# A change to a kernel

A Trainium2 kernel in raw Bass. Each change is traced through the code before it is run; then its result is given, and at the end why.

## The inputs

From the reference program:

~~~python
D_MODEL = 1024
BATCH = 1
SEQ = 256
DEPTH = 2
D_FF = 2816
NORM_EPS = 1e-6
LRU_WIDTH = 512
LRU_HEADS = 8
LRU_HEAD_DIM = LRU_WIDTH // LRU_HEADS
LRU_CONV_WIDTH = 4
LRU_C = 8.0
MLA_HEADS = 8
QK_NOPE_DIM = 64
QK_ROPE_DIM = 32
V_HEAD_DIM = 64
Q_LORA_RANK = 384
KV_LORA_RANK = 256
ROPE_THETA = 10000.0
Q_BLOCK = 128
CONV_CH = 512
CONV_WIDTH = 31
N_BRANCH = 3
IN_A = 2 * LRU_WIDTH
IN_B = Q_LORA_RANK + KV_LORA_RANK + QK_ROPE_DIM
IN_C = 2 * CONV_CH
IN_G = N_BRANCH * D_MODEL
D_IN = IN_A + IN_B + IN_C + IN_G
MAX_POS_OFFSET = 4096
N_HEADS = 16
HEAD_DIM = 64
ATTN_WIDTH = N_HEADS * HEAD_DIM
DILATED_PATTERNS = ((128, 1), (512, 4), (2048, 16))
N_GROUPS = len(DILATED_PATTERNS)
FOX_Q_BLOCK = 128
ROT_DIM = HEAD_DIM // 4
ROPE_THETA_2 = 500000.0
D_FF_2 = -(-8 * D_MODEL // (3 * 256)) * 256
RMS_EPS = 1e-6
NEG_INF = -1e30
N_MIXERS = 2
N_A_LAYERS = (DEPTH + 1) // 2
N_B_LAYERS = DEPTH // 2
_drawn_inputs = setup_inputs
def setup_inputs(seed=0):
    out = dict(first_inputs(seed))
    for name, value in second_inputs(seed + 1).items():
        if name != "x":
            out[name + "_2"] = value
    return out
def setup_inputs(seed=0):
    import zlib
    import numpy as np
    out = dict(_drawn_inputs(seed))
    spreads = {}
    factors = {'ffn1_norm': 3.658,
     'mix_norm': 2.968,
     'lru_b_gate': 8.0,
     'q_norm': 8.0,
     'kv_norm': 8.0,
     'conv_ln_g': 3.847,
     'conv_ln_b': 3.898,
     'ffn2_norm': 4.258,
     'a_norm_2': 6.989,
     'b_norm_2': 6.551,
     'ffn_norm_2': 2.667,
     'final_norm_2': 2.667}
    for name, (base, spread) in spreads.items():
        noise = np.random.default_rng([zlib.crc32(name.encode()), seed]).standard_normal(out[name].shape)
        drawn = base * np.exp(spread * noise) if base else spread * noise
        out[name] = __import__('jax').numpy.asarray(drawn.astype(out[name].dtype))
    for name, factor in factors.items():
        out[name] = (out[name] * factor).astype(out[name].dtype)
    return out
~~~

## The kernel

This version passes the check below. Parts that the changes do not touch are left out, as marked.

~~~python
from contextlib import ExitStack
import numpy as np
import concourse.bass as bass
from concourse import mybir
F32, F32R, BF16, I32 = mybir.dt.float32, mybir.dt.float32r, mybir.dt.bfloat16, mybir.dt.int32
ACT, ALU = mybir.ActivationFunctionType, mybir.AluOpType
AX = mybir.AxisListType.X
P = 128
S, D, DEPTH = 256, 1024, 2
RB = S // P
KT = D // P
FF = 2816
UNITS = FF // 256
W = 512
# ... lines 15 to 18 left out
HD, NH, GROUPS, ROT = 64, 16, 3, 16
# ... lines 20 to 29 left out
PAIRS = NH // 2
CHUNKS_OF_PAIR = [(t, g) for t in "qkv" for g in range(GROUPS)]
# ... lines 32 to 35 left out
def dil_run(u, kinds):
    at = [n for n, c in enumerate(dil_chunks(u)) if c[1] in kinds]
# ... lines 38 to 54 left out
FOX_TURNS = (NORM_TURNS + [(f"{qk}{n}", "act" if n % 2 == 0 else "dve") for qk in "qk" for n in range(8)]
             + [(f"o{n}", "split") for n in range(4)])
MIX_UNITS = [("glu", 2, "act"), ("val", 2, "act"), ("pa0", 2, "act"), ("pa1", 2, "act"), ("pb0", 2, "dve"), ("pb1", 1, "dve"),
             ("g00", 2, "dve"), ("uq0", 1, "act"), ("uq1", 1, "act"), ("uk", 1, "act"), ("uv", 0, "act"),
             ("g01", 2, "dve"), ("y00", 1, "dve"), ("y01", 1, "dve"),
             ("g10", 2, "dve"), ("g11", 2, "dve"), ("g20", 2, "dve"), ("g21", 2, "dve"),
# ... lines 61 to 67 stand in the diff
        self.names = [n for n, *_ in items]
        self.kind = {n: k for n, *_, k in items}
        self.items = items
    def place(self, name):
        return self.names.index(name)
    def upto(self, name, *kinds):
        return sum(self.kind[n] in kinds for n in self.names[:self.place(name) + 1])
# ... lines 75 to 78 left out
def turn_counts(turns):
    o = Order(turns)
    return {"turn": len(turns), "thi": o.total("split"), "tdve": o.total("split", "dve"), "tact": o.total("act")}
def unit_counts(units):
    o = Order(units)
    return {"unit": len(units), "udve": o.total("dve", "both"), "uact": o.total("act", "both"), "slot": sum(n for _, n, _ in units)}
COUNTS = {
    "ffn": {"slot": 3 * UNITS, **turn_counts(FFN_TURNS), "x": 4, "norm": 1, "ffn": 1, "gain": 1},
    "mix": {**unit_counts(MIX_UNITS), **turn_counts(MIX_TURNS), "x": 4, "norm": 1, "mix": 1, "gain": 1},
    "fin": {"x": 4, "norm": 1},
    "dil": {**unit_counts(DIL_UNITS), **turn_counts(DIL_TURNS), "x": 4, "norm": 1, "head": NH, "gain": 1},
    "fox": {**unit_counts(FOX_UNITS), **turn_counts(FOX_TURNS), "x": 4, "norm": 1, "head": NH, "gain": 1},
}
KEYS = ("slot", "turn", "thi", "tdve", "tact", "x", "norm", "gain", "ffn", "unit", "udve", "uact", "mix", "head")
LAYER = ("ffn", "mix", "ffn")
TAIL = ("dil", "ffn", "fox", "ffn", "fin")
class Base:
    def __init__(self, at, layer, first, final, ffn_scale):
        self.ffn_scale, self.layer = ffn_scale, layer
        self.first, self.final = first, final
        self.next, self.early = None, False
        self.by_residue = self.loads_final_gain = False
        self.slot, self.unit, self.udve, self.uact = at["slot"], at["unit"], at["udve"], at["uact"]
        self.turn, self.thi, self.tdve, self.tact = at["turn"], at["thi"], at["tdve"], at["tact"]
        self.x, self.norm, self.gain, self.ffn, self.mix, self.head = (at[k] for k in ("x", "norm", "gain", "ffn", "mix", "head"))
        self.ring, self.third = at["slot"] % 3, at["slot"] // 3
def bases():
    assert all(COUNTS[p].get("turn", 0) % 2 == 0 for p in COUNTS)
    at, phases = dict.fromkeys(KEYS, 0), []
    for n, p in enumerate(LAYER * DEPTH + TAIL):
        in_layers = n < len(LAYER) * DEPTH
        phases.append((p, Base(at, n // len(LAYER), first=in_layers and n % len(LAYER) == 0,
                               final=n >= len(LAYER) * DEPTH + len(TAIL) - 2, ffn_scale=0.5 if in_layers else 1.0)))
        at = {k: at[k] + COUNTS[p].get(k, 0) for k in KEYS}
    for (before, b), (p, after) in zip(phases, phases[1:]):
        after.by_residue = p == "dil"
# ... lines 115 to 118 left out
NSLOTS = bases()[1]["slot"]
# ... lines 120 to 134 left out
def program(nc, w_stream, gains, vecs, gate_w, chunks, b_f, fins, consts, x_in, positions, out):
    ctx = ExitStack()
    with ctx:
        def sb(name, shape, dt=F32):
            return ctx.enter_context(nc.sbuf_tensor(name, shape, dt))
        def sem(name):
            return ctx.enter_context(nc.semaphore(name))
# ... lines 142 to 158 left out
        psum = ctx.enter_context(nc.psum_tensor("psum", [P, 8, W], F32))
# ... lines 160 to 168 left out
        ss, rs, rs8, ss4, rs4 = sm(2), sm(2), sm(2), sm(4), sm(4)
        mhalf, lsc, lexp, lt = sm(8), sm(4), sm(4), sm(20)
        negmax, den, rden = sm(32), sm(32), sm(32)
        posf, bf_bc = sm(2), sm(NH)
# ... lines 173 to 215 left out
        x_q, x_k = region(0, RB, NH, HD + 2), region(2112, RB, NH, HD + 2)
# ... lines 217 to 221 left out
        x_lf = region(17664, 6, RB * NH)
        rscr = [region(o_junk + 256 * n, RB, MH, 16) for n in range(4)]
        loaded = [sem(f"loaded{r}") for r in range(3)]
        hi_done, lo_done, slot_used = sem("hi_done"), sem("lo_done"), sem("slot_used")
        turned, thi, tdve, tact = sem("turned"), sem("turn_hi"), sem("turn_dve"), sem("turn_act")
        x_done, ss_done, r_done = sem("x_done"), sem("ss_done"), sem("r_done")
        silu_done, h_row, ffn_out = sem("silu_done"), sem("h_row_done"), sem("ffn_out_in_psum")
        udve, uact = sem("unit_out_dve"), sem("unit_out_act")
# ... lines 230 to 261 left out
        bank = lambda b: psum[:, b]
        pair = lambda u: psum[:, 2 * (u % 2):2 * (u % 2) + 2]
        tbank = lambda t: psum[:, 6 + t % 2]
# ... lines 265 to 268 left out
            return (b.ring + i) % 3
        def third(b, i):
            return b.third + (b.ring + i) // 3
        def product_in(eng, b, units, name):
            eng.wait_ge(slot_used, b.slot + units.slots_upto(name))
        def unit_products(eng, b, j):
            eng.wait_ge(slot_used, b.slot + (2 if isinstance(j, int) and j == 0 else j * 3 + 1))
        def gate_up(b, j):
            if isinstance(j, int) and j == 0:
                return pair(1 if b.final else 0)
            return psum[:, 4:6]
# ... lines 280 to 285 stand in the diff
            return psum[:, 4 + t // 2, (t % 2) * S:(t % 2 + 1) * S]
        def lru_gate(t):
            return psum[:, 6 + t // 2, (t % 2) * S:(t % 2 + 1) * S]
        def place(groups, bank0, h, rb):
            n = groups * (rb + 1) * P
            if groups == 1:
                return psum[:, bank0 + h % 2, rb * P:rb * P + n]
            if rb == 0:
                return psum[:, {4: 4, 6: 5}[bank0], 0:n]
            first_bank = {4: 2, 6: 6}[bank0]
            return psum[:, first_bank:first_bank + 2].rearrange("p a b -> p (a b)")[:, 0:n]
# ... lines 297 to 302 left out
                ins.then_inc(what, 2)
        def scores(groups, h, rb):
            return place(groups, 4, h, rb)
        def turned_p(groups, h, rb):
            return place(groups, 6, h, rb)
        def buffers(groups):
            return 2 if groups == 1 else 1
# ... lines 310 to 316 stand in the diff
            return ap.rearrange("p (c m) -> p c m", c=4) if b.by_residue else ap
        def dil_tiles(u, group):
            pair_, t, g = dil_chunks(u)[group[0]]
            first = "qk".index(t) * GROUPS + g
            return d_T[pair_ % 3][:, first:first + len(group)], [dil_chunks(u)[n][1] for n in group]
        def dil_bank(i):
# ... lines 323 to 326 left out
        def dil_turned_out(first):
            return psum[:, dil_bank(first), 0:P].rearrange("p (c m) -> p c m", c=2)
# ... lines 329 to 333 left out
        def _(sp):
# ... lines 335 to 347 left out
            sp.dma_start(bf_bc, b_f.partition_broadcast(P)).then_inc(rest_in, 16)
            sp.dma_start(gain_f[:], gains[sum("gain" in COUNTS[p] for p, _ in phases)]).then_inc(rest_in, 16)
            def load(b, i, more=0):
                sp.wait_ge(lo_done, b.slot + more + (i + 1))
                src = w_stream[bass.ds(b.slot + more + (i + 3), 1)].rearrange("a p n -> (a p) n")
                sp.dma_start(raw[:, ring(b, i)], src).then_inc(loaded[ring(b, i)], 16)
            def next_gain(b):
                sp.wait_ge(tdve, b.tdve + 4)
                src = gains[bass.ds(b.gain + 1, 1)].rearrange("a p n -> (a p) n")
                sp.dma_start(gain[:], src).then_inc(gain_in, 16)
            def ffn(b):
                for i in range(8):
                    load(b, i)
                if not b.final:
# ... lines 362 to 367 left out
                if b.loads_final_gain:
                    sp.wait_ge(x_done, b.x + 4)
                    sp.dma_start(gfin, fins[1 if b.final else 0].partition_broadcast(P)).then_inc(fin_in, 16)
# ... lines 371 to 400 left out
        def _(act):
            def split(b, i, more=0, thirds=0):
                r = ring(b, i + 2)
                act.wait_ge(loaded[r], (third(b, i + 2) + thirds - (ring(b, i + 2) == 0)) * 16 + 16)
                if not (i == 0 and isinstance(more, int)):
                    act.wait_ge(slot_used, b.slot + more + i)
# ... lines 407 to 447 left out
            def attention(b, heads, h0, groups, p_rows, p_cols, tail=lambda h: None):
                lag = buffers(groups)
                def turned_out(h):
# ... lines 451 to 453 left out
                    if groups == 1:
                        act.activation(p_cols[h % 2], psum[:, 6 + h % 2, 0:3 * P], ACT.Copy).then_inc(pt_act, 1)
# ... lines 456 to 469 left out
            def unit_wait(b, plan, name):
                product_in(act, b, plan, name)
            def ffn(b):
# ... lines 473 to 483 left out
                def silu(j):
                    unit_products(act, b, j)
                    for rb in range(RB):
                        act.activation(f_sg[:, rb], gate_up(b, j)[:, rb, 0:256], ACT.Silu, scale=rs[:, rb:rb + 1]).then_inc(silu_done, 1)
# ... lines 488 to 492 left out
                def unit(j, ahead=3):
                    split(b, -1, more=j * 3, thirds=j)
                    h_hi(j - 1)
                    split(b, 0, more=j * 3, thirds=j)
                    silu(j)
                    if ahead == 3:
                        split(b, 1, more=j * 3, thirds=j)
# ... lines 500 to 520 left out
            def mix(b):
                plan, units, M = Order(MIX_TURNS), Order(MIX_UNITS), b.mix
                done = [0]
                def upto(i):
                    while done[0] <= i:
                        split(b, done[0])
                        done[0] += 1
# ... lines 528 to 535 left out
                def rows(name, dst, scale):
                    if name == "uk":
                        act.wait_ge(uk_in, M + 1)
                    else:
                        unit_wait(b, units, name)
# ... lines 541 to 575 left out
                def turned_out(p):
                    for h in (2 * p, 2 * p + 1):
# ... lines 578 to 580 left out
                        act.activation(ptm[h % 2], psum[:, 6 + h % 2, 0:3 * P], ACT.Copy).then_inc(mla_pt, 1)
                def o_hi(p):
                    act.wait_ge(mla_pv, M * MPAIRS + p + 1)
                    act.activation(latT[:, 0, p], psum[:, 6, 0:S], ACT.Copy).then_inc(mla_hi, 1)
# ... lines 585 to 701 left out
            def dil(b):
# ... lines 703 to 710 left out
                def rows(u):
                    c0, c1 = (n * P for n in dil_run(u, "qk"))
                    unit_wait(b, units, f"u{u}")
# ... lines 714 to 746 left out
                for k in range(2 * NDIL):
                    u, half = divmod(k, 2)
# ... lines 749 to 780 left out
            def fox(b):
                plan = Order(FOX_TURNS)
                units = Order(FOX_UNITS)
                done = [0]
                def upto(i):
                    while done[0] <= i:
                        split(b, done[0])
                        done[0] += 1
# ... lines 789 to 795 left out
                act.activation(x_lf[:, 1], x_lf[:, 0], ACT.Exp, scale=-1.0).then_inc(fox_act, 1)
                upto(2)
                def heads_out(t, dst, half):
                    for n in range(4 * half, 4 * half + 4, 2):
# ... lines 800 to 802 left out
                for t, row, dst, scale in (("q", x_q, x_qT, rs8), ("k", x_k, x_kT, rs)):
                    for n in range(2):
                        u = units.place(f"{t}{n}")
                        unit_wait(b, units, f"{t}{n}")
                        for rb in range(RB):
                            ins = act.activation(row[:, rb, 8 * n:8 * n + 8, 0:HD], pair(u)[:, rb].rearrange("p (h d) -> p h d", d=HD),
                                                 ACT.Copy, scale=scale[:, rb:rb + 1])
                        ins.then_inc(uact, 1)
                        if t == "q" and n == 0:
                            act.wait_ge(fox_pe, 1)
# ... lines 813 to 821 stand in the diff
                upto(13)
                for n in range(2, 4):
                    hi_turns(b, plan, f"o{n}", xTh[:, 2 * n:2 * n + 2])
                upto(COUNTS["fox"]["slot"] - 2)
                next_norm(b)
                upto(COUNTS["fox"]["slot"] - 1)
            def fin(b):
# ... lines 829 to 835 left out
                def out_left(rb):
                    act.wait_ge(r_done, b.norm + rb + 1)
                    act.wait_ge(xg_done, 4 + 2 * rb + 2)
                    act.activation(x[:, rb, 0:W], d_x[:, rb, 0:W], ACT.Copy, scale=rs[:, rb:rb + 1]).then_inc(out_act, 1)
# ... lines 840 to 851 left out
        def _(dve):
            TS, TT, STT = dve.tensor_scalar, dve.tensor_tensor, dve.scalar_tensor_tensor
            def split(b, i, more=0):
                r = ring(b, i + 2)
                dve.wait_ge(hi_done, b.slot + more + (i + 3))
# ... lines 857 to 865 left out
            def norm_lo(b, half):
                for n in (2 * half, 2 * half + 1):
                    dve.wait_ge(thi, b.thi + (n + 1))
                    for i in range(2):
                        t = 2 * n + i
                        ins = STT(in_order(b, xTl[:, t]), by_token(b, tbank(n)[:, i * S:(i + 1) * S]), gain[:, t:t + 1],
                                  in_order(b, xTh[:, t].bitcast(F32)), ALU.mult, ALU.subtract)
                    ins.then_inc(tdve, 1)
            def lo_turns(b, plan, name, lo, hi, gains_=None, at_=None):
# ... lines 875 to 877 left out
                if gains_ is None:
                    TT(lo, src[:, 0:tiles * S].rearrange("p (t s) -> p t s", s=S), hi.bitcast(F32), ALU.subtract).then_inc(tdve, 1)
                else:
                    for i in range(tiles):
                        ins = STT(lo[:, i], src[:, i * S:(i + 1) * S], gains_[i], hi[:, i].bitcast(F32), ALU.mult, ALU.subtract)
                    ins.then_inc(tdve, 1)
            def copy_turn(b, plan, name, dst, parts):
                dve.wait_ge(turned, b.turn + (plan.place(name) + 1))
                dve.tensor_copy(dst, tbank(plan.place(name))[0:parts].rearrange("p (t s) -> p t s", s=S)).then_inc(tdve, 1)
# ... lines 887 to 904 left out
            def residual(u0, scale, ready, quarters):
                for c, rb in quarters:
                    ready(c, rb)
                    xs = x[:, rb, c * W:(c + 1) * W]
                    STT(xs, pair(u0 + c)[:, rb], scale, xs, ALU.mult, ALU.add).then_inc(x_done, 1)
# ... lines 910 to 951 left out
            def unit_wait(b, plan, name):
                product_in(dve, b, plan, name)
            def ffn(b):
# ... lines 955 to 971 left out
                def h_lo(j):
                    for rb in range(RB):
                        dve.wait_ge(thi, b.thi + j * 2 + (5 + rb))
                        rows = slice(rb * P, (rb + 1) * P)
                        TT(h_of(b, j, 1)[:, :, rows], psum[:, 6 + rb, 0:256].rearrange("p (t s) -> p t s", s=P),
                           h_of(b, j, 0)[:, :, rows].bitcast(F32), ALU.subtract).then_inc(tdve, 1)
                def unit(j, ahead=3):
                    split(b, -1, more=j * 3)
                    h_lo(j - 1)
                    split(b, 0, more=j * 3)
                    h_rows(j)
                    if ahead == 3:
                        split(b, 1, more=j * 3)
# ... lines 985 to 991 left out
                def ready(c, rb):
                    if c == 1 and rb == 1:
                        dve.wait_ge(slot_used, b.slot + 3 * UNITS)
# ... lines 995 to 1019 left out
            def mix(b):
                plan, units, M = Order(MIX_TURNS), Order(MIX_UNITS), b.mix
                done = [0]
                def upto(i):
                    while done[0] <= i:
                        split(b, done[0])
                        done[0] += 1
# ... lines 1027 to 1046 left out
                def biased(name, c, dst):
                    u, n = units.place(name), CHUNKS[c][1]
                    unit_wait(b, units, name)
# ... lines 1050 to 1053 left out
                    ins.then_inc(udve, 1)
# ... lines 1055 to 1061 left out
                def merge(n):
                    name, c = f"y{n // 2}{n % 2}", n % 2
                    unit_wait(b, units, name)
                    dve.wait_ge(g_sig, M * 6 + (n + 1))
                    cols, g, y = slice(c * W, (c + 1) * W), g_row[:, G_BUFFER[n]], pair(units.place(name))
                    if n < 2:
                        TT(merged[:, :, cols], y, g, ALU.mult).then_inc(udve, 1)
# ... lines 1069 to 1071 left out
                    TT(g, y, g, ALU.mult).then_inc(udve, 1)
                    dve.drain()
                    TT(merged[:, :, cols], merged[:, :, cols], g, ALU.add).then_inc(merged_done if n >= 4 else merged_two, 1)
# ... lines 1075 to 1098 left out
                def o_lo(p):
                    dve.wait_ge(mla_hi, M * MPAIRS + p + 1)
                    TT(latT[:, 1, p], psum[:, 6, 0:S], latT[:, 0, p].bitcast(F32), ALU.subtract).then_inc(mla_lo, 1)
                dve.wait_ge(vec_in, M * 16 + 16)
                lam = vec_("lam", 0, 4)
                STT(lt[:, 0:4], lam, -1.0, lam, ALU.mult, ALU.max).then_inc(lam_dve, 1)
# ... lines 1105 to 1118 left out
                for n in range(2):
# ... lines 1120 to 1124 left out
                    ins.then_inc(tdve, 1)
# ... lines 1126 to 1208 left out
                TT(cacc, cacc, over(psum[:, 4, 0:S], 4), ALU.subtract).then_inc(cent_done, 1)
                upto(26)
                dve.wait_ge(var_in, M + 1)
                TS(crs[:, 0], psum[:, 5, 0:S], EPS, None, ALU.add).then_inc(vare_done, 1)
# ... lines 1213 to 1235 left out
                ready = lambda c, rb: dve.wait_ge(slot_used, b.slot + 35 + c)
# ... lines 1237 to 1240 left out
            def dil(b):
                plan, units = Order(DIL_TURNS), Order(DIL_UNITS)
                norm_lo(b, 1)
                def v_out(u):
# ... lines 1245 to 1254 left out
                    ins.then_inc(udve, 1)
                def tiles_out(u, n):
# ... lines 1257 to 1265 left out
                    if len(set(kinds)) == 1:
                        TS(dst, src, HD ** -0.5 if kinds[0] == "q" else 1.0, None, ALU.mult).then_inc(tdve, 1)
                    else:
                        TS(dst[:, 0], src[:, 0], HD ** -0.5, None, ALU.mult)
                        dve.tensor_copy(dst[:, 1], src[:, 1]).then_inc(tdve, 1)
# ... lines 1271 to 1290 left out
                dve.tensor_copy(rs_res, psum[:, 4, 0:RB]).then_inc(rs_moved, 1)
                dve.drain()
                for k in range(2, 2 * NDIL):
                    u, half = divmod(k, 2)
                    if k - 2 in DIL_TWO:
                        o_lo(DIL_TWO[k - 2])
                    if half == 0 and u:
# ... lines 1298 to 1306 left out
                    if half and u:
# ... lines 1308 to 1326 left out
                def ready(c, rb):
                    dve.wait_ge(slot_used, b.slot + k + 3 + c)
                def normed_residual(c):
                    for rb in range(RB):
                        ready(c, rb)
                        cols = slice(c * W, (c + 1) * W)
                        STT(x[:, rb, cols], d_x[:, rb, cols], rs_f[:, rb:rb + 1], pair(units.place("wo0") + c)[:, rb],
                            ALU.mult, ALU.add).then_inc(x_done, 1)
# ... lines 1335 to 1338 left out
            def fox(b):
                plan, units = Order(FOX_TURNS), Order(FOX_UNITS)
                done = [0]
                def upto(i):
                    while done[0] <= i:
                        split(b, done[0])
                        done[0] += 1
                if not b.early:
                    norm_lo(b, 0)
# ... lines 1348 to 1357 stand in the diff
                dve.wait_ge(fox_act, 1)
                TS(x_lf[:, 2], x_lf[:, 2], 0.0, None, ALU.min)
                log1p(x_lf[:, 3], x_lf[:, 1], x_lf[:, 4], x_lf[:, 5], x_lf[:, 0], (-1.0, x_lf[:, 2])).then_inc(fox_dve, 1)
                for idx, (t, dst) in enumerate((("q", x_qT), ("q", x_qT), ("k", x_kT), ("k", x_kT))):
                    half = idx % 2
                    upto(2 * idx + 3)
                    for n in range(4 * half + 1, 4 * half + 4, 2):
                        copy_turn(b, plan, f"{t}{n}", dst[0:HD + 2, 2 * n:2 * n + 2], HD + 2)
                def v_out(n):
                    unit_wait(b, units, f"v{n}")
                    for rb in range(RB):
                        ins = TS(x_v[:, rb, n * W:(n + 1) * W], pair(units.place(f"v{n}"))[:, rb], rs[:, rb:rb + 1], None, ALU.mult)
                    ins.then_inc(udve, 1)
# ... lines 1371 to 1373 left out
                def more(h):
                    if h == 1:
                        v_out(1)
                    if h == NH:
                        for n in range(2):
                            lo_turns(b, plan, f"o{n}", xTl[:, 2 * n:2 * n + 2], xTh[:, 2 * n:2 * n + 2], at_=4 + n)
                attention(b, NH, 0, 1, x_pt, x_o, more=more)
# ... lines 1381 to 1383 left out
                def ready(c, rb):
                    dve.wait_ge(slot_used, b.slot + last + c)
# ... lines 1386 to 1390 left out
            def fin(b):
                for rb in range(RB):
                    dve.wait_ge(r_done, b.norm + rb + 1)
                    dve.drain()
                    TS(x[:, rb, W:], d_x[:, rb, W:], rs[:, rb:rb + 1], None, ALU.mult).then_inc(out_dve, 1)
# ... lines 1396 to 1401 left out
        def _(pool):
            TS, TT = pool.tensor_scalar, pool.tensor_tensor
# ... lines 1404 to 1406 left out
            def rms(b):
                wait(ss_done, b.norm * 2 + 2)
                TS(rs, ss, 1.0 / D, EPS, ALU.mult, ALU.add)
# ... lines 1410 to 1412 left out
                TS(rs8, rs, HD ** -0.5, None, ALU.mult).then_inc(r_done, 1)
            def double_rms(b):
# ... lines 1415 to 1429 left out
                TT(rs, rs, rs_f, ALU.mult).then_inc(r_done, 1)
# ... lines 1431 to 1438 left out
            def mix(b):
# ... lines 1440 to 1459 left out
                def with_conv_bias(c):
# ... lines 1461 to 1467 left out
                    TT(merged[:, :, cols], merged[:, :, cols], bias_g, ALU.add).then_inc(bias_merged, 1)
                    pool.drain()
                wait(tdve, b.tdve + plan.upto("val1", "split", "dve"))
# ... lines 1471 to 1511 left out
            def fox(b):
                wait(x_done, b.x + 4)
                pool.memset(x_q[:, :, :, HD:HD + 1], 1.0)
                pool.memset(x_k[:, :, :, HD + 1:HD + 2], 1.0).then_inc(fox_ones, 1)
# ... lines 1516 to 1550 left out
            TS(ang[:, 1], ang[:, 1], -1.0, np.pi / 2, ALU.mult, ALU.add).then_inc(trig_pool, 1)
# ... lines 1552 to 1571 left out
        def _(pe):
            def use(b, i, kts, cols, hi, lo, ready, dst, start, stop, more=0, order=None, done=None):
                r = ring(b, i)
                first = isinstance(i, int) and isinstance(more, int) and b.slot + more + i == 0
                if not first:
                    pe.wait_ge(lo_done, b.slot + more + (i + 1))
                for n, (kt, at_) in enumerate(kts):
                    if first and n < 3:
                        pe.wait_ge(piece_lo, n + 1)
                    elif first:
                        pe.wait_ge(lo_done, 1)
                    ready(kt)
                    for rb in range(RB):
                        rows = slice(rb * P, (rb + 1) * P)
                        for k, (s, w) in enumerate(((hi, whi), (hi, wlo), (lo, whi))):
                            ins = pe.matmul(dst(rb), s(kt)[:, rows], w[:, r, at_:at_ + cols],
                                            start=start and n == 0 and k == 0, stop=stop and n == len(kts) - 1 and k == 2)
                return ins
            def norm_turn(b, n):
                pe.wait_ge(x_done, b.x + (2 if n < 2 else 4))
                if n >= 2 or b.early:
                    pe.wait_ge(tdve, b.tdve + (n - 1))
# ... lines 1594 to 1601 left out
            def x_ready(b):
                def ready(kt):
                    if kt == 2:
                        norm_turn(b, 2)
                        norm_turn(b, 3)
                    if kt % 2 == 0:
                        pe.wait_ge(tdve, b.tdve + (kt // 2 + 1))
                return ready
            xh, xl = (lambda kt: xTh[:, kt]), (lambda kt: xTl[:, kt])
            never = lambda kt: None
            def ffn(b):
                if not b.early:
                    norm_turns(b)
                def up(i, half, ready=never, more=0, j=1):
                    ins = use(b, i, [(4 * half + k, k * W) for k in range(4)], W, xh, xl, ready, lambda rb: gate_up(b, j)[:, rb],
                              half == 0, half == 1, more=more)
                    ins.then_inc(slot_used, 1)
                def down_block(i, j, c, rb, more=0, start=False, stop=False):
                    pe.wait_ge(tdve, b.tdve + j * 2 + 6)
                    pe.wait_ge(lo_done, b.slot + more + (i + 1))
# ... lines 1622 to 1628 left out
                def down(i, j, more=0, first=False):
# ... lines 1630 to 1632 left out
                    ins.then_inc(slot_used, 1)
                def turn_h(j):
                    for rb in range(RB):
                        pe.wait_ge(tdve, b.tdve + j * 2 + (3 + rb))
# ... lines 1637 to 1639 left out
                def unit(j, first=False):
                    if not first:
                        pe.wait_ge(h_row, b.ffn * UNITS + j)
                    up(-1, 0, more=j * 3)
                    if first:
                        pe.wait_ge(h_row, b.ffn * UNITS + j)
                    turn_h(j - 1)
                    up(0, 1, more=j * 3)
                    down(1, j - 1, more=j * 3, first=first)
                def last_units():
# ... lines 1650 to 1655 left out
                    if not b.next:
# ... lines 1657 to 1663 left out
                        down_block(before, j - 1, 1, 1).then_inc(slot_used, 1)
                        down_block(last, j, 0, 1, stop=True).then_inc(ffn_out, 1)
                        down_block(last, j, 1, 1, stop=True).then_inc(slot_used, 1)
# ... lines 1667 to 1674 left out
                    down_block(before, j - 1, 1, 1).then_inc(slot_used, 1)
                    norm_turns(b.next)
                    down_block(last, j, 1, 0, stop=True).then_inc(ffn_out, 1)
                    down_block(last, j, 1, 1, stop=True).then_inc(slot_used, 1)
# ... lines 1679 to 1684 left out
            def turn(b, plan, name, parts, at_=None):
                t = plan.place(name)
                dst = tbank(t) if at_ is None else bank(at_)
                if t >= 2:
# ... lines 1689 to 1691 left out
                    else:
                        pe.wait_ge(tdve, b.tdve + plan.upto(before, "split", "dve"))
# ... lines 1694 to 1696 left out
            def turns_left(b, plan, name):
                pe.wait_ge(tact, b.tact + plan.upto(name, "act"))
                pe.wait_ge(tdve, b.tdve + plan.upto(name, "split", "dve"))
            def units_left(b, units, name):
                pe.wait_ge(uact, b.uact + units.upto(name, "act"))
                pe.wait_ge(udve, b.udve + units.upto(name, "dve"))
            def unit_free(b, units, name):
                u = units.place(name)
                if u >= 2:
# ... lines 1706 to 1708 left out
                    elif units.kind[before] == "dve":
                        pe.wait_ge(udve, b.udve + units.upto(before, "dve"))
            def whole(b, units, name, i, slots, cols, hi, lo, ready, k_per_slot=4, between=None, col0=0):
                unit_free(b, units, name)
                u = units.place(name)
                for s in range(slots):
                    kts = [(s * k_per_slot + k, k * cols) for k in range(k_per_slot)]
                    ins = use(b, i + s, kts, cols, hi, lo, ready, lambda rb: pair(u)[:, rb, 0:cols], s == 0, s == slots - 1)
                    ins.then_inc(slot_used, 1)
                    if s == 0 and between:
                        between()
            def attention(b, heads, h0, groups, p_rows, p_cols, q_of, k_of, masks, v_of, before_pv=lambda: None):
# ... lines 1721 to 1747 left out
                def pv(h, rb):
                    round_ = (h - h0) // 8
# ... lines 1750 to 1762 left out
                def first_scores():
# ... lines 1764 to 1785 left out
            def mix(b):
# ... lines 1787 to 1789 left out
                x_in_place = x_ready(b)
# ... lines 1791 to 1890 left out
                def latents_out(kt):
                    if kt in (0, 2):
                        pe.wait_ge(tdve, b.tdve + plan.upto(f"lat{kt // 2}", "split", "dve"))
                whole(b, units, "uq0", 13, 1, QR, lath, latl, latents_out, k_per_slot=3)
                whole(b, units, "uq1", 14, 1, QR, lath, latl, never, k_per_slot=3)
                pe.wait_ge(tdve, b.tdve + plan.upto("lat3", "split", "dve"))
# ... lines 1897 to 1919 left out
                def out(c, kt):
                    if kt % 2 == 0 and c == 0:
                        pe.wait_ge(tdve, b.tdve + plan.upto(f"m{kt // 2}", "split", "dve"))
# ... lines 1923 to 1926 left out
                    if kt % 4 == 3:
                        ins.then_inc(slot_used, 1)
# ... lines 1929 to 1942 left out
            def dil(b):
# ... lines 1944 to 1955 left out
                def scores_of(first):
                    pair_, blk = dil_item(first)[0] // 2, dil_item(first)[1]
                    if first % 4 == 0:
                        u = dil_unit_of(pair_, "k", GROUPS - 1)
                        for n in range(len(dil_groups(u))):
                            if n == 0:
                                pe.wait_ge(tact, b.tact + plan.upto(f"t{u}.0", "act"))
                            else:
                                pe.wait_ge(tdve, b.tdve + plan.upto(f"t{u}.1", "dve", "split"))
                        if len(dil_groups(u)) == 1:
                            pe.wait_ge(tdve, b.tdve + plan.upto(f"t{u}.0", "dve", "split"))
# ... lines 1967 to 1983 left out
                def pv(first):
                    pair_, blk = dil_item(first)[0] // 2, dil_item(first)[1]
                    if first % 4 == 0:
                        pe.wait_ge(udve, b.udve + units.upto(f"u{dil_unit_of(pair_, 'v', GROUPS - 1)}", "both"))
# ... lines 1988 to 2005 left out
                for u in range(NDIL):
                    if u >= 2:
                        pe.wait_ge(uact, b.uact + units.upto(f"u{u - 2}", "act", "both"))
                        pe.wait_ge(udve, b.udve + units.upto(f"u{u - 2}", "both"))
                    for half in range(2):
                        i = 2 * u + half
                        for n in range(4):
                            kt = 4 * half + n
                            ins = step(i, n, xh, xl, kt, lambda rb: pair(u)[:, rb], kt == 0, kt == 7, ready=never if u else first_ready)
                            if n == 3:
                                ins.then_inc(slot_used, 1)
# ... lines 2017 to 2021 left out
                            if n == 1:
                                if half and u:
# ... lines 2024 to 2033 left out
                pe.wait_ge(udve, b.udve + units.upto(f"u{u - 1}", "both"))
                def out(c, kt):
                    pe.wait_ge(item_out, 2 * kt + 2)
                    return step(i + 2 * (kt // 4) + c, kt % 4, oh, ol, kt, lambda rb: pair(u + c)[:, rb], kt == 0, kt == 7)
# ... lines 2038 to 2041 left out
                out(0, 3).then_inc(slot_used, 1)
# ... lines 2043 to 2049 left out
                out(1, 3).then_inc(slot_used, 1)
# ... lines 2051 to 2057 left out
                out(0, 7).then_inc(slot_used, 1)
                out(1, 4)
                out(1, 5)
                norm_turns(b.next)
                out(1, 6)
                out(1, 7).then_inc(slot_used, 1)
            def fox(b):
                plan, units = Order(FOX_TURNS), Order(FOX_UNITS)
# ... lines 2066 to 2072 stand in the diff
                    pe.matmul(psum[:, 4, 0:NH], con_("upper"), lf[:, 0], start=True, stop=True)
                    pe.matmul(psum[:, 4, NH:2 * NH], con_("upper"), lf[:, 1], start=True, stop=False)
                    pe.matmul(psum[:, 4, NH:2 * NH], ones[:], lf[:, 0], start=False, stop=True).then_inc(fox_pe, 1)
                def turns(t, src, half):
                    def go():
                        pe.wait_ge(uact, b.uact + units.upto(f"{t}{half}", "act"))
                        if t == "q" and half == 0:
                            pe.wait_ge(fox_act, 2)
                            pe.wait_ge(fox_ones, 1)
                        for n in range(4 * half, 4 * half + 4):
                            turn(b, plan, f"{t}{n}", [(i * S + rb * P, src[:, rb, 2 * n + i]) for i in range(2) for rb in range(RB)])
                    return go
# ... lines 2085 to 2095 stand in the diff
                                            for i in range(2) for rb in range(RB)], at_)
                def first_o(h):
                    if h >= NH and h < NH + 2:
                        pe.wait_ge(o_done, o_base + 1)
                        o_turn(h - NH, at_=4 + h - NH)
                o_base = o_count[0]
                run(first=2, tail=first_o)
                def out(c, k):
                    u = units.place(f"wo{c}")
                    def ready(kt):
                        if kt % 2 == 0:
                            pe.wait_ge(tdve, b.tdve + plan.upto(f"o{kt // 2}", "split", "dve"))
                        if c == 1 and kt == 6:
                            norm_turns(b.next)
                    ins = use(b, 13 + 2 * k + c, [(4 * k + n, n * W) for n in range(4)], W, xh, xl, ready, lambda rb: pair(u)[:, rb], k == 0, k == 1)
                    ins.then_inc(slot_used, 1)
# ... lines 2112 to 2126 left out
def weight_slots(a):
    def unit(w, c0, c1, per=4):
        n = w.shape[0] // P
        for k in range(0, n, per):
            yield tiles_of(w, range(k, min(k + per, n)), c0, c1)
    def ffn(w1, w2):
        def up(j):
            gu = np.concatenate([w1[:, 256 * j:256 * (j + 1)], w1[:, FF + 256 * j:FF + 256 * (j + 1)]], axis=1)
            yield from unit(gu, 0, W)
        def down(j):
            yield tiles_of(w2, (2 * j, 2 * j + 1), 0, D)
        yield from up(0)
        for j in range(1, UNITS):
            yield from up(j)
            yield from down(j - 1)
        yield from down(UNITS - 1)
    def mix(n):
# ... lines 2144 to 2146 left out
        yield from unit(w, pc0 + W, pc0 + 2 * W)
        yield from unit(w, pc0, pc0 + W)
        yield from unit(w, 0, W)
        yield from unit(w, W, 2 * W)
        yield from unit(w, pb0, pb0 + W)
        yield from unit(w, pb0 + W, pc0, per=KT)
        def gate(n):
            yield from unit(w, pg0 + n * W, pg0 + (n + 1) * W)
        def branch(out_w):
            for c in range(2):
                yield from unit(a[out_w][n], c * W, (c + 1) * W)
        yield from gate(0)
        for c in range(2):
            yield from unit(a["w_uq"][n], QR * c, QR * (c + 1), per=3)
        ukv = a["w_ukv"][n].reshape(KVR, MH, NOPE + VD)
        ukv = np.concatenate([ukv[:, :, :NOPE].reshape(KVR, -1), ukv[:, :, NOPE:].reshape(KVR, -1)], axis=1)
        yield from unit(ukv, 0, D, per=2)
        yield from gate(1)
        yield from branch("lru_w_out")
        for g in range(2, 6):
            yield from gate(g)
        yield from branch("mla_w_o")
        yield from branch("conv_w_out")
        for k in range(2):
            for c in range(2):
                yield tiles_of(a["w_out"][n], range(4 * k, 4 * k + 4), c * W, (c + 1) * W)
    for n in range(DEPTH):
        yield from ffn(a["ffn1_w1"][n], a["ffn1_w2"][n])
        yield from mix(n)
        yield from ffn(a["ffn2_w1"][n], a["ffn2_w2"][n])
    w = a["a_w_in_2"][0].reshape(D, GROUPS, 3, PAIRS, P)
    for u in range(NDIL):
        yield from unit(np.concatenate([w[:, g, "qkv".index(t), pair_] for pair_, t, g in dil_chunks(u)], axis=1), 0, W)
    w = a["a_w_out_2"][0]
    for k in range(2):
        for c in range(2):
# ... lines 2183 to 2190 stand in the diff
        for c in range(2):
            yield tiles_of(w, range(4 * k, 4 * k + 4), c * W, (c + 1) * W)
    yield from ffn(a["ffn_w_gu_2"][1], a["ffn_w_down_2"][1])
def shape_constants():
    i = np.arange(P)
    con = np.zeros((P, NCON), np.float32)
# ... lines 2197 to 2273 left out
~~~

## The check

Each version is built for the chip and then run in the instruction-level simulator with its race detector on. The run must end, and the outputs must be finite and agree with the reference within bounds. A version can fail by a data race, a semaphore race, a deadlock, NaN or inf, wrong values, a read of memory that it has not written, or a refusal by the build. The simulator fills memory that was never written with NaN and refuses most reads of bytes that still belong to an earlier tile.

## Change 1, to the kernel above

~~~diff
--- before.py
+++ after.py
@@ -61,7 +61,7 @@
              ("y10", 1, "dve"), ("y11", 1, "dve"), ("y20", 1, "dve"), ("y21", 1, "dve"),
              ("wo0", 2, "x"), ("wo1", 2, "x")]
 DIL_UNITS = [(f"u{n}", 2, "both" if dil_run(n, "v") else "act") for n in range(NDIL)] + [("wo0", 2, "x"), ("wo1", 2, "x")]
-FOX_UNITS = ([("f", 1, "dve")] + [(f"{t}{n}", 2, "dve" if t == "v" else "act") for t in "qkv" for n in range(2)]
+FOX_UNITS = ([("q0", 3, "act")] + [(f"{t}{n}", 2, "dve" if t == "v" else "act") for t in "qkv" for n in range(2)][1:]
              + [("wo0", 2, "x"), ("wo1", 2, "x")])
 class Order:
     def __init__(self, items):
@@ -280,6 +280,8 @@
         def h_of(b, j, part):
             t0 = 2 if isinstance(j, int) and j == UNITS - 1 else 0
             return braT[:, part, t0:t0 + 2]
+        def fox_f(rb):
+            return psum[:, 4 + rb, 0:NH]
         def mla_scores(h, rb):
             return psum[:, 6 + h % 2, rb * P:rb * P + (rb + 1) * P]
         def conv_acc(t):
@@ -310,7 +312,7 @@
         def output_lag(groups):
             return 4 if groups == 1 else 2
         def o_banks(groups, round_):
-            return psum[:, 2 - 2 * (round_ % 2):4 - 2 * (round_ % 2)] if groups == 1 else psum[:, 0:2]
+            return psum[:, 2 * (round_ % 2):2 + 2 * (round_ % 2)] if groups == 1 else psum[:, 0:2]
         def by_token(b, ap):
             return ap.rearrange("p (m c) -> p c m", c=4) if b.by_residue else ap
         def in_order(b, ap):
@@ -813,9 +815,9 @@
                             c = psum[:, 4, 0:RB * NH].rearrange("p (r h) -> p r h", r=RB)
                             act.activation(x_q[:, :, :, HD + 1], c, ACT.Copy)
                             act.activation(x_k[:, :, :, HD], c, ACT.Copy, scale=-1.0).then_inc(fox_act, 1)
-                        upto(2 * u + 1)
+                        upto(2 * u + 3)
                         heads_out(t, dst, n)
-                        upto(2 * u + 2)
+                        upto(2 * u + 4)
                 upto(12)
                 first_o = lambda n: hi_turns(b, plan, f"o{n}", xTh[:, 2 * n:2 * n + 2], at_=4 + n)
                 attention(b, NH, 0, 1, x_p, x_pt, tail=lambda h: first_o(h - (NH - 2)))
@@ -1348,10 +1350,9 @@
                 norm_lo(b, 1)
                 upto(0)
                 dve.wait_ge(r_done, b.norm + 1)
-                unit_wait(b, units, "f")
+                dve.wait_ge(slot_used, b.slot + 2)
                 for rb in range(RB):
-                    ins = STT(x_lf[:, 2, rb * NH:(rb + 1) * NH], pair(0)[:, rb, 0:NH], rs[:, rb:rb + 1], bf_bc, ALU.mult, ALU.add)
-                ins.then_inc(udve, 1)
+                    STT(x_lf[:, 2, rb * NH:(rb + 1) * NH], fox_f(rb), rs[:, rb:rb + 1], bf_bc, ALU.mult, ALU.add)
                 dve.drain()
                 STT(x_lf[:, 0], x_lf[:, 2], -1.0, x_lf[:, 2], ALU.mult, ALU.max).then_inc(fox_dve, 1)
                 upto(1)
@@ -2066,7 +2067,17 @@
                 o_count[0] = 0
                 if not b.early:
                     norm_turns(b)
-                whole(b, units, "f", 0, 1, NH, xh, xl, x_ready(b), k_per_slot=KT)
+                x_in_place = x_ready(b)
+                q0 = pair(units.place("q0"))
+                def q0_half(i, half):
+                    use(b, i, [(4 * half + k, k * W) for k in range(4)], W, xh, xl, never if half else x_in_place, lambda rb: q0[:, rb],
+                        half == 0, half == 1).then_inc(slot_used, 1)
+                def x_turned(kt):
+                    if kt >= 4 and kt % 2 == 0:
+                        pe.wait_ge(tdve, b.tdve + (kt // 2 + 1))
+                q0_half(0, 0)
+                use(b, 1, [(k, k * NH) for k in range(KT)], NH, xh, xl, x_turned, fox_f, True, True).then_inc(slot_used, 1)
+                q0_half(2, 1)
                 def sums():
                     pe.wait_ge(fox_dve, 2)
                     lf = x_lf[:, 3].rearrange("p (r h) -> p r h", r=RB)
@@ -2085,11 +2096,10 @@
                 first_scores, run = attention(b, NH, 0, 1, x_p, x_pt, lambda h, g: x_qT[0:HD + 2, h], lambda h, g: x_kT[0:HD + 2, h],
                                               (maskb[:, P:2 * P], maskb[:, 0:2 * P]), lambda h, g, kb: x_v[:, kb, h * HD:(h + 1) * HD],
                                               before_pv=lambda: units_left(b, units, "v1"))
-                todo = [None, turns("q", x_q, 0), turns("q", x_q, 1), turns("k", x_k, 0), turns("k", x_k, 1), first_scores]
-                for n, name in enumerate(("q0", "q1", "k0", "k1", "v0", "v1")):
-                    whole(b, units, name, 1 + 2 * n, 2, W, xh, xl, never, between=todo[n])
-                    if n == 0:
-                        sums()
+                todo = [turns("q", x_q, 0), turns("q", x_q, 1), turns("k", x_k, 0), turns("k", x_k, 1), first_scores]
+                sums()
+                for n, name in enumerate(("q1", "k0", "k1", "v0", "v1")):
+                    whole(b, units, name, 3 + 2 * n, 2, W, xh, xl, never, between=todo[n])
                 turns_left(b, plan, "k7")
                 def o_turn(n, at_=None):
                     turn(b, plan, f"o{n}", [(i * S + rb * P, x_o[:, rb, (2 * n + i) * P:(2 * n + i + 1) * P])
@@ -2183,8 +2193,11 @@
             yield tiles_of(w, range(4 * k, 4 * k + 4), c * W, (c + 1) * W)
     yield from ffn(a["ffn_w_gu_2"][0], a["ffn_w_down_2"][0])
     w = a["b_w_in_2"][0]
+    first, second = unit(w, 0, W)
+    yield first
     yield from unit(w, 3 * NH * HD, 3 * NH * HD + NH, per=KT)
-    for c in range(6):
+    yield second
+    for c in range(1, 6):
         yield from unit(w, c * W, (c + 1) * W)
     w = a["b_w_out_2"][0]
     for k in range(2):
~~~

### Trace

1. The diff, hunk by hunk.
- `FOX_UNITS`: unit "f" disappears. q0 becomes unit 0 with 3 slots, and every later unit index falls by one.
- `fox_f(rb)`: new view, banks 4 and 5, columns 0:16.
- `o_banks` for one group: rounds swap banks, round 0 to 0:2 and round 1 to 2:4.
- ACT fox: `upto(2*u+3)` and `upto(2*u+4)` replace +1 and +2.
- DVE fox: waits `slot_used` at b.slot+2, reads `fox_f`, and no longer increments `udve` here.
- PE fox: q0 first half on slot 0, f on slot 1, q0 second half on slot 2; `sums()` then precedes a loop over five units.
- Weight stream: order is q0 first half, f, q0 second half, then c=1..5.

2. Slot counts. Old: 1+6*2+4=17. New: 3+5*2+4=17. `slots_upto` gives q0 3, q1 5, k0 7, k1 9, v0 11, v1 13, equal to the old sums. The PE loop uses slots 3+2n: q1 on 3,4 and v1 on 11,12; `out` still starts at 13. In `weight_slots`, `unit(w,0,W)` with per=4 and 8 k-tiles yields exactly two tiles, so the unpack works and the stream matches. Closed.

3. ACT splits. Old q0 had u=1, giving `upto(3)` and `upto(4)`; new u=0 gives 3 and 4. For k1, old u=4 gives 9,10 and new u=3 gives 9,10. Identical.

4. Can the start deadlock? Slot 2 needs `lo_done` b.slot+3, from `split(b,0)` on ACT and DVE. That refill's ring entry needs slot 0 consumed, which `q0_half(0,0)` signals. DVE runs `upto(0)` before waiting for b.slot+2. PE reaches that value after f on slot 1, without needing DVE's f read. ACT's `upto(2)` needs slot_used b.slot+2, already given by f. `sums` waits fox_dve 2, which needs fox_act 1; nothing in that circle waits for `sums`. No cycle.

5. Are transposed activations ready? `q0_half(0,0)` takes kt 0..3 through `x_in_place`: tdve +1 at kt 0, norm turns 2 and 3 plus tdve +2 at kt 2. The f product takes kt 0..7 with `x_turned`: tdve +3 at kt 4 and +4 at kt 6. The second q0 half follows with kt 4..7. All covered.

6. Do banks 4 and 5 collide? The preceding FFN used them for `gate_up`; its last down blocks wait on h tiles derived from those reads, before fox begins on PE. `sums` overwrites bank 4 only after fox_dve 2, and the same in-order DVE queue had read `fox_f` before it and drained. The STT has one PSUM input, which is legal. Scores come later still. The accumulation of q0 stays in banks 0,1, so f's start in banks 4,5 clears no bits of q0. Closed.

7. `udve` counts. Removing f takes one increment and one "dve" entry together; v0 becomes upto 1 and v1 upto 2, and `COUNTS` is recomputed from the list. `unit_free`: q1 is u=1, no wait, but x_done b.x+4 was waited at kt 2 of q0, so the FFN result in banks 2:4 is already read. k0 (u=2) waits for q0 through uact. v0 waits for k0, v1 for k1. Consistent.

8. Attention banks. Old v0 was u=5 in banks 2:4, v1 u=6 in 0:2, and rounds went 2:4 then 0:2. New v0 is u=4 in 0:2, v1 u=5 in 2:4, rounds 0:2 then 2:4. The mirror holds, and `before_pv` drains v1. wo0 moves from u=7 (2:4) to u=6 (0:2), the banks of round 0 in both versions. wo1 moves from u=8 (0:2) to u=7 (2:4).

9. Who uses those banks after fox? The FFN after fox has n = total-2, so `final` is True. `gate_up(b, 0)` returns `pair(1 if b.final else 0)`, banks 2:4, and the diff leaves it alone. Before the change 2:4 held wo0, the output finished first. After mix, "wo0" is unit 22, even, and non-final FFNs use pair(0): again wo0's banks. Now the final FFN's first gate/up product lands on wo1's banks instead.

10. Is that product ordered behind the wo1 residual? Residual c=1 waits `slot_used` at `last + c`, raised by the last wo1 matmul, then DVE reads `pair(u0 + 1)` and raises x_done to +3 and +4. PE meanwhile called `norm_turns(b.next)` at kt 6 of wo1, where turns 0 and 1 need only x_done +2, the wo0 quarters. Straight after wo1, the FFN issues its first up half. At kt 0, `x_ready` waits only tdve +1, from `norm_lo` half 0. The x_done +4 wait stands in `norm_turn(b,2)`, reached only at kt 2. So kt 0 and 1 write banks 2 and 3 with start set, before any printed wait on the wo1 residual. The `lo_done` wait at kt 0 is for slot 0's split, which DVE likely issues before the wo1 residual, so it does not order this PSUM read.

11. Could tdve +1 close it? It would if DVE ran `norm_lo` half 0 after the wo1 residual. The fox lines placing it are left out. Printed facts bear on it: norm turns 0 and 1 are issued inside wo1 on x_done +2, and `gate_up` has a special final case whose only visible effect was to select wo0's banks in each phase. Both show that half 0 is meant to finish without the wo1 quarters, so tdve +1 does not carry that order.

12. Consequence. PE writes banks 2:4 while DVE may still read wo1 there, same banks and quadrants. The Trainium skill's PSUM page says such an overlap of TensorE write and VectorE read raises a collision and is not arbitrated; an early start would also replace wo1 sums. The race detector would report the unordered pair before values are compared. The rest of the change traces clean; the forecast is a data race at the entry of the last FFN, with the hidden position of `norm_lo` as the remaining uncertainty.

Verdict before the run: it fails with a data race (chance of passing: 10 in 100).

### Result

The version failed with a data race.

~~~text
PsumBankConflict: PSUM bank conflict (core 0): DVE READ(psum) and the earlier PE WRITE(psum) both use PSUM bank 2, partitions 0-31, and nothing orders them: the earlier instruction is PE instruction #8582 and engine DVE is only synchronized with PE instructions through #8579.
Prior Instruction I-12724 :  PE Matmult out=[dt.float32@psum_set+1024:[[4096, 128], [1, 512]]] in=[dt.float32r@whi_set:[[6144, 128], [1, 512]], dt.float32r@xTl_set:[[2048, 128], [1, 128]]] start_tensor_calc=False stop_tensor_calc=False tile_size=(128, 128) tile_position=(0, 0) 
Current Instruction I-4720 : DVE TensorScalarPtr wait:S[slot_used]>=294 out=[dt.float32@x_set+512:[[2048, 128], [1, 512]]] in=[dt.float32@psum_set+1024:[[4096, 128], [1, 512]], 1, dt.float32@x_set+512:[[2048, 128], [1, 512]]] op0=AluOpType.mult reverse0=False op1=AluOpType.add reverse1=False apply_transpose=False is_tensor_scalar_addr=False is_scalar_tensor_tensor=True is_tensor_tensor_scan=False negate_second_output=False  update:S[x_done]++1
~~~

## Trying a fix

Steps 9 and 10 found this fault. The DVE wait `slot_used` >= 294 is wo1's end (277 + 17); its read at `psum`+1024 is bank 2, wo1's rb 0. PE #8582 is the third matmul after #8579: `gate_up(b, 0)` at kt 0. That product must return to wo0's banks, now `pair(0)`.

~~~diff
--- before.py
+++ after.py
@@ -276,5 +276,5 @@
         def gate_up(b, j):
             if isinstance(j, int) and j == 0:
-                return pair(1 if b.final else 0)
+                return pair(0)
             return psum[:, 4:6]
         def h_of(b, j, part):
~~~

Fox's wo0 now sits in banks 0 and 1, and `norm_turn` 0 already waits for its two residual quarters, x_done +2, before the last FFN starts. Banks 2 and 3 are first written by later down products, behind the x_done +4 wait. PE, ACT and DVE share `gate_up`, so writer and readers move together, and no count changes. The remaining risk is a left-out line that names the old final banks directly, or a second race behind this one. Chance of passing: 87 in 100.

The patched version passed the check.

The run confirms the cure: `return pair(0)` sends the product to wo0's banks again, with no added wait; it was not run on a chip. It gives up no part of the change. Three forecast claims rest on left-out lines and are likely only: "its two residual quarters" (fox's residual call), "first written by later down products" (the target in `down_block`), and that DVE reads through `gate_up` (`h_rows`).

## Why change 1 failed

The rule: a product that starts before the last residual quarters are read may enter only banks whose reads PE has already waited for. Before the change `pair(1 if b.final else 0)` met it, because wo0 was fox's unit 7 and lay in banks 2:4; the x_done +2 wait in norm turns 0 and 1 covered it.

A chip would be exposed to harm: the Trainium skill's PSUM page says the hardware neither arbitrates nor stalls such an overlap, and a matmul with start overwrites sums not yet read.

The trace in hindsight. The forecast before the run was right. Steps 9 and 10 decided it.

Two details are false. Step 4: "needs slot 0 consumed". `split(b,0)` refills the entry of slot 2, last used by slot -1, and its ACT `slot_used` wait is skipped for i=0. The absence of a cycle stands. Step 10: "kt 0 and 1 write banks 2 and 3 with start set". `start and n == 0 and k == 0` sets it at kt 0 alone, for the first of its three products in each bank.

Step 11 inferred where fox places `norm_lo` half 0, which is left out. The message settles that doubt: nothing orders the residual read against the PE write, so tdve +1 did not protect it.

To carry over. When a change shifts unit numbers that select PSUM pairs by parity, recheck the next phase's hard-coded entry pair against the last unit still being read, and find the first wait that covers that read.
